# A change to a kernel

A Trainium2 kernel in Tile. Each change is traced through the code before it is run; then its result is given, and at the end why.

## The inputs

From the reference program:

~~~python
D_MODEL = 1024
BATCH = 1
SEQ = 256
DEPTH = 2
CHUNK = 64
HEAD_DIM = 64
SWA_HEADS = 8
SWA_KV_HEADS = 2
SWA_GROUP = SWA_HEADS // SWA_KV_HEADS
SWA_WINDOW = 128
SWA_WIN_CHUNKS = (SWA_WINDOW + CHUNK - 1) // CHUNK
RWKV_HEADS = 4
RWKV_W_RANK = 64
RWKV_A_RANK = 64
RWKV_G_RANK = 128
RWKV_GN_EPS = 64e-5
FOX_HEADS = 4
FOX_BLOCK = 128
DSA_HEADS = 4
IDX_HEADS = 4
IDX_DIM = 64
DSA_TOPK_MAX = 256
DSA_BLOCK = 128
D_FF = 2816
N_EXPERTS = 8
TOP_K = 2
D_FF_EXPERT = 1408
N_DENSE = (DEPTH + 1) // 2
N_MOE = DEPTH // 2
N_BRANCHES = 4
DN_ALPHA = (2 * DEPTH) ** 0.25
DN_BETA = (8 * DEPTH) ** -0.25
LN_EPS = 1e-5
ATTN_SCALE = HEAD_DIM ** -0.5
IDX_SCALE = IDX_DIM ** -0.5
IDX_W_SCALE = IDX_HEADS ** -0.5
SWA_Q = SWA_HEADS * HEAD_DIM
SWA_KV = SWA_KV_HEADS * HEAD_DIM
RWKV_W = RWKV_HEADS * HEAD_DIM
FOX_W = FOX_HEADS * HEAD_DIM
DSA_W = DSA_HEADS * HEAD_DIM
MIX_WIDTHS = (SWA_Q, RWKV_W, FOX_W, DSA_W)
MIX_WIDTH = SWA_Q + RWKV_W + FOX_W + DSA_W
D_IN = sum(IN_GROUPS)
def setup_inputs(seed=0):
    out = dict(first_inputs(seed))
    for name, value in second_inputs(seed + 1).items():
        if name != "x":
            out[name + "_2"] = value
    return out
def setup_inputs(seed=0):
    import zlib
    import numpy as np
    out = dict(_drawn_inputs(seed))
    spreads = {}
    factors = {'swa_sinks': 8.0,
     'rwkv_w_up': 8.0,
     'rwkv_a0': 7.995,
     'rwkv_k_k': 8.0,
     'rwkv_k_a': 3.975,
     'rwkv_gn_g': 4.98,
     'rwkv_gn_b': 7.933,
     'gate_bias': 3.769,
     'router_b': 4.769,
     'b_mod_2': 2.89,
     'norm_mix_2': 8.0,
     'moba_q_norm_2': 8.0,
     'moba_k_norm_2': 8.0,
     'moba_out_norm_2': 8.0,
     'diff_q_norm_2': 8.0,
     'diff_k_norm_2': 8.0,
     'diff_lambda_2': 4.545,
     'diff_subln_2': 8.0,
     'norm_ffn_2': 7.114}
    for name, (base, spread) in spreads.items():
        noise = np.random.default_rng([zlib.crc32(name.encode()), seed]).standard_normal(out[name].shape)
        drawn = base * np.exp(spread * noise) if base else spread * noise
        out[name] = __import__('jax').numpy.asarray(drawn.astype(out[name].dtype))
    for name, factor in factors.items():
        out[name] = (out[name] * factor).astype(out[name].dtype)
    return out
~~~

## The kernel

This version passes the check below. Parts that the changes do not touch are left out, as marked.

~~~python
import math
from contextlib import ExitStack
import numpy as np
import concourse.bass as bass
import concourse.tile as tile
from concourse import mybir
F32 = mybir.dt.float32
F32R = mybir.dt.float32r
I32 = mybir.dt.int32
U8 = mybir.dt.uint8
AF = mybir.ActivationFunctionType
OP = mybir.AluOpType
# ... lines 13 to 15 left out
P = 128
S = 256
NT = 2
DM = 1024
KT = DM // P
DEPTH = 2
HD = 64
ALPHA = (2 * DEPTH) ** 0.25
# ... lines 24 to 29 left out
NE = 8
NEG = -1.0e30
KAPPA = -0.5 * math.exp(-0.5)
ROPE_THETA = 500000.0
C_RWKV, C_FOX, C_DSA, C_GATE = 768, 1792, 2564, 3272
# ... lines 35 to 47 stand in the diff
    def __init__(self, srcs, k, n):
        self.srcs, self.k, self.n = srcs, k, n
def units(w, rows, cols, kk):
# ... lines 51 to 53 left out
    while r < rows[1]:
        k = min(kk, (rows[1] - r) // P)
        srcs, o = [], 0
        for a, b in cols:
            srcs.append((w[r : r + k * P, a:b], o))
            o += b - a
        out.append(Unit(srcs, k, n))
        r += k * P
    return out
# ... lines 63 to 74 stand in the diff
            for ap, c0 in u.srcs:
# ... lines 76 to 81 stand in the diff
        if self.si < self.di and self.si - self.dn < WB:
            u = self.us[self.si]
            w = u.k * u.n
            raw = self.raw.pop(self.si)
# ... lines 86 to 92 stand in the diff
            self.load()
    def take(self, n):
        r = []
        for _ in range(n):
            while self.si <= self.ti:
# ... lines 98 to 103 stand in the diff
    def done(self):
        self.dn = self.ti
class Lazy:
    def __init__(self, K):
        self.K, self.d = K, {}
    def __getitem__(self, i):
        if i not in self.d:
            self.d[i] = self.K.b2(dt=F32R)
        return self.d[i]
class Model:
    ENG = {"EngineType.PE": "PE", "EngineType.DVE": "DVE", "EngineType.Activation": "ACT",
           "EngineType.Pool": "POOL", "EngineType.SP": "SP"}
    def __init__(self):
        self.free = {"PE": 0.0, "DVE": 0.0, "ACT": 0.0, "POOL": 0.0, "SP": 0.0}
# ... lines 118 to 130 stand in the diff
        if eng == "ACT":
            return 210 + 0.98 * n if op == "Activation" else 170 + 0.86 * n
        if op in ("Memset", "Iota"):
            return 100 + 0.85 * n
# ... lines 135 to 160 stand in the diff
            if self.transposing:
                ns = 109
        else:
            ns = self.cost(eng, op, n) + (90 if eng == "DVE" else 190) * (len(outs) > 1)
        t = self.free[eng]
        for a in ins:
            t = max(t, self.w.get(a, 0.0))
        for a in outs:
            t = max(t, self.r.get(a, 0.0))
            if eng != "PE":
                t = max(t, self.w.get(a, 0.0) - lag)
        self.free[eng] = end = t + ns
# ... lines 173 to 175 left out
        for a in ins:
            self.r[a] = max(self.r.get(a, 0.0), end)
        for a in outs:
            self.w[a] = end + lag
# ... lines 180 to 186 stand in the diff
        self.tc, self.nc, self.i, self.out = tc, tc.nc, ins, out
        self.hook = self.model.note
# ... lines 189 to 193 left out
        self.wp = pool("wp", bufs=2)
        self.sp = pool("sp", bufs=2)
        self.bp = pool("bp", bufs=1)
        self.pp = pool("pp", bufs=4, space=PSUM)
# ... lines 198 to 200 left out
        self.xp = None
        self.nraw = 0
# ... lines 203 to 208 stand in the diff
        self.n += 1
        kw = {} if bufs is None else {"bufs": bufs}
        if hasattr(self, "acct"):
            b = int(np.prod(shape[1:])) * (1 if dt == U8 else 4)
            k = {id(self.cp): "cp", id(self.wp): "wp", id(self.sp): "sp", id(self.bp): "bp"}.get(id(pool), "?")
            self.acct[k, tag] = max(self.acct.get((k, tag), 0), b * (bufs or (2 if k == "sp" else 1)))
# ... lines 215 to 221 stand in the diff
        return self.model.free["PE"]
    @clock.setter
    def clock(self, t):
        self.model.free["PE"] = t
    def c(self, shape, tag, dt=F32):
        return self.t(self.cp, list(shape), tag, dt)
    def s(self, shape, tag, dt=F32, bufs=None):
        pool = self.s1 if tag in STACK1 else self.sp
        return self.t(pool, list(shape), tag, dt, bufs)
    def raw(self):
        n = self.nraw % (RAWB + (RAWX if self.xp else 0))
        self.nraw += 1
        if n < RAWB:
            return self.t(self.wp, [P, 1024], "raw", bufs=RAWB)
        return self.t(self.xp, [P, 1024], "raw", bufs=RAWX)
    def more_raw(self):
        self.es1.close()
        self.xp = self.es.enter_context(self.tc.tile_pool(name="xp", bufs=1))
        self.nraw = RAWB
    def b2(self, shape=(P, 2, S), dt=F32):
        return self.t(self.bp, list(shape), "b2", dt, bufs=B2)
    def acc(self):
        return self.t(self.pp, [P, 512], "acc")
    def sm(self):
        return self.t(self.pp, [P, 512], "sm")
    def mark(self, name):
        if hasattr(self, "marks"):
            self.marks.append((int(self.nc.get_next_instruction_name().split("-")[1]), name))
# ... lines 250 to 254 left out
    def tr(self, out, in_, ident):
        self.model.transposing = True
        r = self.nc.tensor.transpose(out, in_, ident)
        self.model.transposing = False
        return r
    def spawn(self, gen, name):
        b = Bg(gen, name)
        b.ready = self.clock
        self.bgs.append(b)
        return b
    def advance(self, b):
        self.mark(b.name)
# ... lines 267 to 294 stand in the diff
        self.mark(self.main)
    def acquire(self, what, n):
        while self.free[what] < n:
            yield 300
        self.free[what] -= n
    def release(self, what, n):
        self.free[what] += n
    def phase(self, name):
        self.main = name
# ... lines 304 to 307 left out
    def mm_w(self, ps, w, x, start, stop):
        (wh, wl), (xh, xl) = w, x
        self.mm(ps, wh, xh, start, False)
        self.mm(ps, wh, xl, False, False)
        self.mm(ps, wl, xh, False, stop)
    def mm_x(self, ps, x, w, start, stop):
        (wh, wl), (xh, xl) = w, x
        self.mm(ps, xh, wh, start, False)
        self.mm(ps, xh, wl, False, False)
        self.mm(ps, xl, wh, False, stop)
    def consts(self):
# ... lines 319 to 323 left out
        cmp = lambda tag, op: nc.vector.tensor_scalar(getattr(self, tag), jp[:, :P], 0.0, None, op0=op)
# ... lines 325 to 331 left out
        self.onesr = self.c([P, P], "onesr", F32R)
        nc.vector.tensor_copy(self.onesr, self.ones)
# ... lines 334 to 348 left out
        self.slots = self.c([P, P], "slots")
        nc.gpsimd.iota(self.slots, pattern=[[1, P]], base=0, channel_multiplier=0,
                       allow_small_or_imprecise_dtypes=True)
# ... lines 352 to 382 left out
    def rows_to_cols(self, rows, tag):
# ... lines 384 to 388 left out
        o, at = 0, []
# ... lines 390 to 394 left out
        ps = self.sm()
# ... lines 396 to 399 left out
    def layer_consts(self, l, L):
# ... lines 401 to 405 left out
        c, at = yield from self.rows_to_cols(rows, f"cols{l}")
        L.update(mu=c[:, at[0] : at[0] + 8], kk=c[:, at[3] : at[3] + 2], rk=c[:, at[5] : at[5] + 2])
# ... lines 408 to 414 left out
        L.update(w0h=h[:, 0:2], a0h=h[:, 2:4], gbh=h[:, 4:36], kah=h[:, 36:38], ka1=h[:, 38:40])
# ... lines 416 to 426 left out
        L.update(wa=wa, gu=gu, gn=gn, sinks=sk[:, :8], fb=sk[:, 8:])
# ... lines 428 to 451 left out
    def cols_T(self, ps, us, c, xT):
        for u, (wh, wl) in enumerate(us):
            for k in range(4):
                xh, _ = self.xk(xT, u * 4 + k)
# ... lines 456 to 458 left out
        for u, (wh, wl) in enumerate(us):
            for k in range(4):
                _, xl = self.xk(xT, u * 4 + k)
# ... lines 462 to 465 left out
        ps = self.acc().rearrange("p (a b) -> p a b", a=2)
# ... lines 467 to 477 left out
        ps = [[self.acc() for _ in range(2)] for _ in range(NT)]
# ... lines 479 to 503 left out
    def ln_stats(self, z, eps):
        nc = self.nc
        bs = self.s([P, 2, 6], "ln_bs")
# ... lines 507 to 526 left out
    def rms_apply(self, x, h, st, rows):
        nc = self.nc
        for n in range(2):
            nc.vector.scalar_tensor_tensor(h[n], x[n], st[:, 2:3], rows[0][n], op0=OP.mult, op1=OP.mult)
            eng = nc.vector if n else nc.gpsimd
            eng.tensor_add(h[n], h[n], rows[1][n])
    def normed_T(self, update, stats, apply, src, after):
        nc = self.nc
        xT = self.new_xT()
        lows = []
# ... lines 537 to 567 left out
        ps = self.sm()
# ... lines 569 to 571 left out
    def soft_max(self, ps, masks, sink=None):
# ... lines 573 to 611 left out
        ps = [self.scores(*qk[h]) for h in range(2)]
# ... lines 613 to 627 left out
        ps = self.sm()
# ... lines 629 to 658 left out
    def mix(self, ps, mu):
        nc = self.nc
        raw = self.s([P, 2, S + 1], "mixraw", bufs=1)
# ... lines 662 to 669 left out
    def mixer(self, l, xT, lc, L, before_out):
        nc = self.nc
        self.phase("in_V")
        V = [self.b2((P, 456)) for _ in range(NT)]
        for t, ps in enumerate(self.nat_chunk(xT, 456)):
            nc.scalar.copy(V[t], ps)
        self.join(lc)
        mu = L["mu"]
# ... lines 678 to 683 left out
        side = {1: self.spawn(self.rwkv(l, lo, k0, rr, vv, L, oh, ol), "rwkv")}
# ... lines 685 to 690 left out
        side[2] = self.spawn(self.fox(fq, fk, V, L, oh, ol), "fox")
# ... lines 692 to 694 left out
        kx = [self.b2() for _ in range(2)]
# ... lines 696 to 698 left out
        dq = self.b2()
        nc.scalar.mul(dq, self.pair_T(xT), 0.125)
        side[3] = self.spawn(self.dsa(qi, kx, dq, V, oh, ol), "dsa")
        del qi, dq
        sq = [self.b2() for _ in range(2)]
        for c in range(2):
            nc.scalar.mul(sq[c], self.pair_T(xT), 0.125)
        side[0] = self.spawn(self.swa(sq, kx, V, L, oh, ol), "swa")
        del sq, kx, V
        gt, mt, mh, ml = {}, {}, [], []
        off = (0, 4, 6, 8, 10)
        nb = 0
        for what, b in PLAN:
            self.phase(f"{what}{b}")
# ... lines 713 to 719 stand in the diff
                continue
            self.join(side[b])
            nb += 1
            rows = range(off[b], off[b + 1])
            ws = self.W.take(len(rows))
            for c in range(4):
                ps = self.acc().rearrange("p (a b) -> p a b", a=2)
                for j in range(2):
                    s = slice(c * 256 + j * P, c * 256 + (j + 1) * P)
                    for r, (wh, wl) in zip(rows, ws):
                        self.mm_w(ps[:, j], (wh[:, 0, s], wl[:, 0, s]), (oh[r // 2][:, r % 2], ol[r // 2][:, r % 2]),
                                  r == rows[0], r == rows[-1])
                if c == 3:
                    self.W.done()
                self.tick()
                g = gt.pop((c, b))
# ... lines 736 to 741 left out
                if nb == 4:
                    mh.append(self.b2(dt=F32R))
                    ml.append(self.b2(dt=F32R))
# ... lines 745 to 747 left out
            for r in sorted({r // 2 for r in rows}):
                oh.d.pop(r), ol.d.pop(r)
        self.phase("w_out")
        before_out()
        return self.out_proj(lambda k: (mh[k // 2][:, k % 2], ml[k // 2][:, k % 2]), KT)
    def swa(self, sq, kx, V, L, oh, ol):
        for pr in range(4):
            g = pr // 2
            qk, vs, sinks = [], [], []
            for h in range(2):
                hp = slice(h * HD, (h + 1) * HD)
                qk.append((sq[pr // 2][hp, pr % 2], kx[0 if h == g else 1][hp, 0]))
                vs.append([V[t][:, g * HD : (g + 1) * HD] for t in range(NT)])
                sinks.append(L["sinks"][:, 2 * pr + h : 2 * pr + h + 1])
            masks = [(self.wmask[:, 0, :P], self.wmask[:, 1])] * 2
            yield from self.attend_pair(qk, masks, sinks, vs,
                                        lambda: (oh[pr // 2][:, pr % 2], ol[pr // 2][:, pr % 2]))
            yield AUTO
    def fox(self, fq, fk, V, L, oh, ol):
        nc = self.nc
        z = self.s([P, NT, 4], "fz")
        e = self.s([P, NT, 4], "fe")
        for t in range(NT):
            nc.vector.tensor_add(z[:, t], V[t][:, 384:388], L["fb"])
# ... lines 772 to 778 left out
        ps = self.sm()
# ... lines 780 to 782 left out
        c = self.s([P, NT, 4], "fc")
        nc.vector.tensor_copy(c, ps[:, :8].rearrange("p (a b) -> p a b", a=2))
        ncol = self.s([P, NT, 4], "fnc")
        nc.vector.tensor_scalar(ncol, c, -1.0, None, op0=OP.mult)
        yield AUTO
        for pr in range(2):
            masks, qk, vs = [], [], []
            for h in range(2):
                n = 2 * pr + h
                ck = self.sm()
# ... lines 793 to 799 stand in the diff
                                               op0=OP.add, op1=OP.add)
                masks.append((mk[:, :P], mk[:, P:]))
                hp = slice(h * HD, (h + 1) * HD)
                qk.append((fq[hp, pr], fk[hp, pr]))
                vs.append([V[t][:, 128 + n * HD : 128 + (n + 1) * HD] for t in range(NT)])
            yield AUTO
            yield from self.attend_pair(qk, masks, None, vs, lambda: (oh[3][:, pr], ol[3][:, pr]))
            yield AUTO
    def dsa(self, qi, kx, dq, V, oh, ol):
        nc = self.nc
        wi = self.s([P, NT, 4], "dwi")
# ... lines 811 to 814 left out
        for t in range(NT):
            nk = (t + 1) * P
            sc = self.s([P, 256], "dsc")[:, :nk]
            for n in range(4):
# ... lines 819 to 822 left out
                rl = self.s([P, 384], "tmp", bufs=3)
                nc.scalar.activation(rl[:, :nk], ps[:, :nk], AF.Relu, scale=0.125)
                if n == 0:
                    nc.vector.tensor_scalar(sc, rl[:, :nk], wi[:, t, 0:1], None, op0=OP.mult)
                else:
# ... lines 828 to 840 stand in the diff
            nc.vector.tensor_scalar(sl[t], scs[t], -3.2e38, NEG, op0=OP.is_gt, op1=OP.mult)
        for pr in range(2):
            qk = []
            for h in range(2):
                hp = slice(h * HD, (h + 1) * HD)
                qk.append((dq[hp, pr], kx[0 if h == 0 else 1][hp, 1]))
            vs = [[V[t][:, 388:452] for t in range(NT)]] * 2
            yield from self.attend_pair(qk, [sl, sl], None, vs, lambda: (oh[4][:, pr], ol[4][:, pr]))
            yield AUTO
    def rwkv(self, l, lo, k0, rr, vv, L, oh, ol):
        nc = self.nc
        wa, gu = L["wa"], L["gu"]
        v4 = lambda x: x.rearrange("p a (t c) -> p a t c", t=NT)
        tw = self.s([P, S], "r_tw", bufs=1)
# ... lines 855 to 863 left out
        for j in range(2):
            nc.scalar.activation(tz[:, j], zw[:, j], AF.Tanh, bias=L["w0h"][:, j : j + 1], scale=0.5)
            nc.scalar.activation(ta[:, j], za[:, j], AF.Tanh, bias=L["a0h"][:, j : j + 1], scale=0.5)
        kk = self.b2()
        for j in range(2):
            nc.vector.tensor_scalar(kk[:, j], k0[:, j], L["kk"][:, j : j + 1], None, op0=OP.mult)
# ... lines 870 to 878 left out
        mid = self.s([P, 2, NT, 1], "r_mid")
# ... lines 880 to 883 left out
        nc.scalar.activation(px, ct, AF.Exp, scale=KAPPA)
        nc.scalar.activation(ip, ct, AF.Exp, scale=-KAPPA)
# ... lines 886 to 900 left out
        B, K = ta, k0
# ... lines 902 to 904 left out
        nc.vector.tensor_mul(v4(K), v4(kp), ip[:, :, :, 1:])
        fac = self.s([P, 2], "r_fac", bufs=1)
        nc.vector.tensor_mul(fac, px[:, :, 0, P], ip[:, :, 1, 0])
        rk = q
        for j in range(2):
            nc.vector.scalar_tensor_tensor(rk[:, j], rr[:, j], L["rk"][:, j : j + 1], kp[:, j], op0=OP.mult, op1=OP.mult)
        sg = self.s([P, S], "r_tw", bufs=1)
        nc.scalar.activation(sg, lo[:, 1], AF.Tanh, scale=0.5)
# ... lines 913 to 920 left out
        if not hasattr(self, "lev"):
# ... lines 922 to 931 left out
        for n, src in enumerate((B, K)):
# ... lines 933 to 938 left out
        for t in range(NT):
            for n in range(4):
# ... lines 941 to 945 left out
                self.mm(ps[:, :256], B[hp, j, t * P : (t + 1) * P], ar, True, True)
                self.mm(ps[:, 256:], K[hp, j, t * P : (t + 1) * P], ar, True, True)
# ... lines 948 to 954 stand in the diff
            nc.sync.dma_start(M[n * 8 : (n + 1) * 8], zd[n].rearrange("(b w) -> b w", b=8)[:, : 16 * P]
                              .rearrange("b (r c) -> b r c", r=16)[:, :, :16])
# ... lines 957 to 960 left out
        pr = self.s([HD, 16, 16], "r_X", bufs=4)
        for r in range(1, 16):
            o = pr[:, :r, :r]
            nc.vector.tensor_tensor(o, tm[:, :r, 0, :r].rearrange("p k c -> p c k"),
# ... lines 965 to 971 stand in the diff
        cm = self.s([P, 8, 2, 16], "r_X", bufs=4)
        nc.sync.dma_start(cm.rearrange("p s f c -> p s (f c)"),
# ... lines 974 to 986 left out
        for v in range(3):
            b, last = 16 << v, v == 2
            half = lambda ap, e: ap.rearrange("p (n e b) -> p n e b", e=2, b=b)[:, :, e]
            Xs = {}
            for (t, j), T in Tt.items():
                n = HD if last else P
                px_ = self.sm()[:, : 2 * n].rearrange("p (a b) -> p a b", a=2)
                for h in range(2):
                    self.mm(px_[:, h], Z[t, 2 * j + h][:, 0], T[:, 0, h, :n], True, True)
# ... lines 996 to 1002 stand in the diff
                for h in range(2):
                    if last:
# ... lines 1005 to 1008 left out
                if last:
                    nc.vector.tensor_copy(T[:HD, 1, :, HD:], pu[:HD, 1])
                else:
                    for f in range(2):
# ... lines 1013 to 1019 stand in the diff
        for t in range(NT):
            r1s, sas = [], []
            for j in range(2):
# ... lines 1023 to 1029 left out
                r1 = self.s([P, P], "r_r1")
                nc.scalar.copy(r1, p1[:, :P])
                r1s.append(r1)
            yield AUTO
            for j in range(2):
# ... lines 1035 to 1037 left out
                sa = self.s([P, P], "r_sa")
                nc.scalar.copy(sa, p2[:, :P])
                sas.append(sa)
# ... lines 1041 to 1061 left out
            ys = self.s([P, 256], "r_ys")
            nc.scalar.copy(ys, py)
            bs = self.s([P, 4, 6], "r_bs")
# ... lines 1065 to 1099 left out
    def ffn(self, xT, before_out):
# ... lines 1101 to 1169 left out
    def load_router(self):
        nc, i = self.nc, self.i
        raw = self.s([P, KT, NE], "rt_w", bufs=1)
        nc.sync.dma_start(raw, i["router_w"][0].rearrange("(k p) e -> p k e", p=P))
        rb = self.s([P, NE], "rt_b", bufs=1)
        nc.sync.dma_start(rb, bcast(i["router_b"][0:1], NE))
        w = self.s([P, KT, 2 * NE], "rt_wh", F32R, 1)
        self.split(w[:, :, :NE], w[:, :, NE:], raw)
        self.router = w, rb
# ... lines 1179 to 1182 left out
        ps = self.sm()
# ... lines 1184 to 1209 left out
        ps = self.sm()
# ... lines 1211 to 1272 left out
    def experts(self, D, cwr, xn, W, last=None):
# ... lines 1274 to 1347 left out
        for e in range(NE + 1):
# ... lines 1349 to 1360 left out
            if last and e % 2 == 1 and e < NE - 1:
                xg[e // 2 + 1] = self.gather(D, xn, e // 2 + 1)
            if e < NE:
                cols(e, 2)
                if e == NE - 1:
                    hidden_T()
                    if last:
                        last()
        return y
    def moe(self, box, xd, rows, pre, mod, gains):
        nc = self.nc
        self.phase("route")
        xT = box.pop()
        pre.clear()
        x = box.pop()
        xn = [[[self.b2((P, 512), F32R) for _ in range(2)] for _ in range(NT)] for _ in range(2)]
# ... lines 1377 to 1385 left out
        def last():
            box.append(self.load_x(xd))
            pre["rows"] = self.load_rows(mod[1:2], mod[0:1], own=True)
            pre["rows1"] = self.load_rows(*rows)
            self.join(gains)
        y = self.experts(D, cwr, xn, self.W, last)
        z = box.pop()
# ... lines 1393 to 1396 left out
        n = nc.values_load(cnt[0:1, 0:1], min_val=0, max_val=S)
        with self.tc.If(n > P):
            x2 = self.load_x(xd)
            xn = [[[self.b2((P, 512), F32R) for _ in range(2)] for _ in range(NT)] for _ in range(2)]
            for t in range(NT):
                for n in range(2):
# ... lines 1403 to 1446 stand in the diff
            q = HD if m in norm else 0
            r = self.b2((HD + 1, 512))
            c = slice(m * DM + n * 512, m * DM + (n + 1) * 512)
# ... lines 1450 to 1463 stand in the diff
            r = r[q : q + 1]
            if q:
                nc.vector.scalar_tensor_tensor(r, ps[q : q + 1], 1.0, r, op0=OP.add, op1=OP.mult)
# ... lines 1467 to 1486 stand in the diff
        iv = self.s([P, 8], "rp_iv", bufs=1)
        for k in range(8):
# ... lines 1489 to 1518 left out
    def gains(self, l, G):
        nc, i = self.nc, self.i
        g = self.s([P, 2, 256], "gn", bufs=1).rearrange("p a b -> p (a b)")[:, : 5 * HD].rearrange("p (a b) -> p a b", a=5)
        for n, k in enumerate(("moba_q_norm_2", "moba_k_norm_2", "moba_out_norm_2", "diff_q_norm_2", "diff_k_norm_2")):
# ... lines 1523 to 1541 left out
        G.update(mq=g[:, 0], mk=g[:, 1], mo=g[:, 2], dq=g[:, 3], dk=g[:, 4], sub=sub, nlam=lam[:, 2:3])
# ... lines 1543 to 1550 left out
    def nat_chunk(self, xT, n=512):
        us = self.W.take(4)
        out = []
        for t in range(NT):
            s = slice(t * P, (t + 1) * P)
            ps = self.acc()[:, :n]
            for g, (wh, wl) in enumerate(us):
                for j in range(2):
                    xh, _ = self.xk(xT, 2 * g + j)
# ... lines 1560 to 1563 left out
            for g, (wh, wl) in enumerate(us):
                for j in range(2):
                    _, xl = self.xk(xT, 2 * g + j)
# ... lines 1567 to 1594 left out
        ps = self.sm().rearrange("p (a b) -> p a b", a=4)
# ... lines 1596 to 1634 left out
    def wait_for(self, *bs):
        while not all(b.over for b in bs):
            yield 500
    def moba(self, qT, kT, mv, G, oh, ol):
# ... lines 1639 to 1665 left out
        yield from self.wait_for(*subs)
        yield from self.out_norm(u, den, 8, G["mo"], HD, oh, ol)
    def diff(self, qT, kT, dv, G, oh, ol):
# ... lines 1669 to 1704 left out
        yield from self.wait_for(*subs)
        yield from self.out_norm(u, den, 4, G["sub"], P, oh, ol)
    def layer2(self, l, xT, G, before_out):
# ... lines 1708 to 1717 left out
        def qk(g, name):
            o = [self.b2() for _ in range(2)]
            xs = nat()
            return o, [self.spawn(self.qk_norm(xs[t], g, o, t), name) for t in range(NT)]
        def after(bs, gen):
            yield from self.wait_for(*bs)
            yield from gen
        dq, b0 = qk(G["dq"], "dq")
        dk, b1 = qk(G["dk"], "dk")
        dv = nat()
        d = self.spawn(after(b0 + b1, self.diff(dq, dk, dv, G, oh2, ol2)), "diff")
        mq, b2 = qk(G["mq"], "mq")
        mk, b3 = qk(G["mk"], "mk")
        mv = nat()
        m = self.spawn(after(b2 + b3, self.moba(mq, mk, mv, G, oh, ol)), "moba")
        self.phase("join2")
        self.join(d)
        self.phase("w_out2")
        before_out()
        def rest():
            self.join(m)
# ... lines 1739 to 1741 left out
        return self.out_proj(aT, KT, tail=4, split_at=(4, rest))
    def build(self):
# ... lines 1744 to 1749 left out
        self.W = Stream(self, us)
        self.W.limit = end_moe
        self.phase("start")
        x = self.load_x(i["x"][0])
        self.W.load(4)
        L = {}
        lc = self.spawn(self.layer_consts(0, L), "consts")
        self.advance(lc)
        self.consts()
        none = lambda *a: None
        xT = self.normed_T(none, none, none, lambda t: x[t], none)
        del x
# ... lines 1762 to 1768 stand in the diff
            def f():
                pre["x"] = self.load_x(xd)
                pre["rows"] = self.load_rows(*rows)
            return f
        def lnr(l, n):
            return i["ln_g"][l, n : n + 1], i["ln_b"][l, n : n + 1]
        def xdram():
            return self.t(self.dp, [S, DM], "xd", bufs=2)
        def post(ps, new_xd):
            self.phase("ln")
            x, rows = pre["x"], pre["rows"]
# ... lines 1780 to 1786 left out
        ps = self.mixer(0, xT, lc, L, ahead(xd, *lnr(0, 0)))
        del xT
        xd = xdram()
        _, xT = post(ps, xd)
        self.phase("ffn")
        lc = self.spawn(self.layer_consts(1, L), "consts")
        rope = self.spawn(self.rope_tables(), "rope")
        ps = self.ffn(xT, ahead(xd, *lnr(0, 1)))
        del xT
# ... lines 1796 to 1806 stand in the diff
        box = [x, xT]
        del x, xT
        x = self.moe(box, xd, lnr(1, 1), pre, mod, gains)
        self.W.limit = len(us)
        self.W.load()
        rows1 = pre["rows1"]
        st = [self.ln_stats(x[t], LN_EPS) for t in range(NT)]
        for t in range(NT):
            self.ln_apply(x[t], st[t], rows1)
        update = none
        for l in range(DEPTH):
            for half in range(2):
# ... lines 1819 to 1821 left out
                rows = pre["rows"]
                hs = [[self.b2((P, 512)) for _ in range(2)] for _ in range(NT)]
                xT = self.normed_T(update, lambda t: self.rms_stats(x[t], hs[t]),
                                   lambda t, st: self.rms_apply(x[t], hs[t], st, rows), lambda t: hs[t],
                                   lambda t: self.store_x(xd, x, t))
# ... lines 1827 to 1832 stand in the diff
                        pre["rows"] = self.load_rows(mod[r + 4 : r + 5], mod[r + 3 : r + 4], own=True)
                if half == 0:
# ... lines 1835 to 1840 stand in the diff
                    self.join(gains)
                del xT
                x = pre["x"]
                def update(t, ps=ps, x=x):
                    for n in range(2):
                        g = self.b2((P, 512))
                        nc.vector.tensor_mul(g, ps[t][n], pre["g"][n])
# ... lines 1848 to 1854 left out
_INS = ["x", "w_in", "swa_sinks", "rwkv_mu", "rwkv_w0", "rwkv_w_up", "rwkv_a0", "rwkv_a_up", "rwkv_g_up", "rwkv_k_k",
        "rwkv_k_a", "rwkv_r_k", "rwkv_gn_g", "rwkv_gn_b", "fox_f_bias", "gate_bias", "w_branch", "w_out", "ln_g",
        "ln_b", "ffn_w1", "ffn_w3", "ffn_w2", "router_w", "router_b", "exp_w1", "exp_w3", "exp_w2", "c_2",
        "positions_2", "w_mod_2", "b_mod_2", "norm_mix_2", "w_in_2", "moba_q_norm_2", "moba_k_norm_2",
        "moba_out_norm_2", "diff_q_norm_2", "diff_k_norm_2", "diff_lambda_2", "diff_subln_2", "w_out_2",
        "norm_ffn_2", "w_gate_2", "w_up_2", "w_down_2"]
def kernel(**inputs):
    import concourse.bacc as bacc
    from concourse.bass_utils import run_bass_kernel_spmd
    nc = bacc.Bacc("TRN2", target_bir_lowering=False, num_devices=1, dynamic_dma_scratch_size=4096)
    arrays, aps = {}, {}
    for name in _INS:
        a = np.ascontiguousarray(inputs[name])
        arrays[f"in_{name}_dram"] = a
        aps[name] = nc.dram_tensor(f"in_{name}_dram", a.shape, mybir.dt.from_np(a.dtype), kind="ExternalInput").ap()
    out = nc.dram_tensor("out_0_dram", (1, S, DM), F32, kind="ExternalOutput").ap()
# ... lines 1871 to 1874 left out
~~~

## The check

Each version is built for the chip and then run in the instruction-level simulator with its race detector on. The run must end, and the outputs must be finite and agree with the reference within bounds. A version can fail by a data race, a semaphore race, a deadlock, NaN or inf, wrong values, a read of memory that it has not written, or a refusal by the build. The simulator fills memory that was never written with NaN and refuses most reads of bytes that still belong to an earlier tile. Tile gives a tile its slot at its first write; tiles of one tag take their slots in the order in which the code first writes them, while other ready work may be reordered; a deadlock over slots is found when the kernel is built.

## Change 1, to the kernel above

~~~diff
--- before.py
+++ after.py
@@ -35,13 +35,18 @@
 RAWB = 4
 RAWX = 5
 WB = 6
-B2 = 40
-AUTO = "auto"
-MODS = 2700
-LEAD = 0.0
+B2 = 41
+AUTO, NEXT, CHAIN = "auto", "next", "chain"
+MODS = 1600
+CHAINS = ("rwkv", "fox", "dsa", "swa", "moba", "diff", "dq", "dk", "mq", "mk")
+MODS_IN = ("gates1", "branch0", "branch1", "w_out", "ffn", "ffn2")
+LEAD = 2000.0
+SLACK = 300.0
+AHEAD = 4
+BACKLOG = 1500.0
 PLAN = (("gates", 2), ("gates", 3), ("branch", 2), ("gates", 0), ("branch", 3), ("gates", 1), ("branch", 0), ("branch", 1))
-STACK1 = ("m_raw", "m_acc", "m_nm", "m_bm", "r_X", "r_ys", "mixraw", "dsc", "dsel", "r_tw", "r_sa", "r_r1", "r_S",
-          "dm8", "dwi", "fz", "fnc", "fe", "fc", "r_mv", "r_rs", "r_mid", "r_fac", "m_th", "r_bs")
+STACK1 = ("fmask", "gate", "r_X", "r_ys", "mixraw", "dsc", "dsel", "r_tw", "r_sa", "r_r1", "r_S",
+          "dm8", "dwi", "fz", "fnc", "fe", "fc", "r_mv", "r_rs", "r_mid", "r_fac", "r_bs")
 def bcast(row, n):
     return row.to_broadcast([P, n])
 class Unit:
@@ -63,12 +68,12 @@
 class Stream:
     def __init__(self, K, us):
         self.K, self.us = K, us
-        self.raw, self.w = {}, {}
+        self.raw, self.w, self.lows = {}, {}, []
         self.di = self.si = self.ti = self.dn = 0
         self.limit = len(us)
     def load(self, n=10**6):
         K, nc = self.K, self.K.nc
-        while self.di < min(self.limit, n) and self.di - self.si < RAWB + (RAWX if K.xp else 0):
+        while self.di < min(self.limit, n) and self.di - self.si + len(self.lows) < RAWB + (RAWX if K.xp else 0):
             u = self.us[self.di]
             raw = K.raw()
             rv = raw[:, : u.k * u.n].rearrange("p (k n) -> p k n", k=u.k)
@@ -76,6 +81,9 @@
                 nc.sync.dma_start(rv[:, :, c0 : c0 + ap.shape[1]], ap.rearrange("(k p) m -> p k m", p=P))
             self.raw[self.di] = raw
             self.di += 1
+    def low(self):
+        if self.lows:
+            self.K.nc.vector.tensor_sub(*self.lows.pop())
     def pump(self):
         K, nc = self.K, self.K.nc
         self.load()
@@ -86,7 +94,8 @@
             wh = K.t(K.wp, [P, 1024], "wh", F32R, bufs=WB)
             wl = K.t(K.wp, [P, 1024], "wl", F32R, bufs=WB)
             nc.scalar.copy(wh[:, :w], raw[:, :w])
-            nc.vector.tensor_sub(wl[:, :w], raw[:, :w], wh[:, :w])
+            self.low()
+            self.lows.append((wl[:, :w], raw[:, :w], wh[:, :w]))
             v = "p (k n) -> p k n"
             self.w[self.si] = (wh[:, :w].rearrange(v, k=u.k), wl[:, :w].rearrange(v, k=u.k))
             self.si += 1
@@ -98,6 +107,8 @@
                 at = self.si
                 self.pump()
                 assert self.si > at, "the weights in use leave no room"
+            if self.si == self.ti + 1:
+                self.low()
             r.append(self.w.pop(self.ti))
             self.ti += 1
         return r
@@ -118,13 +129,16 @@
         self.w, self.r, self.rings = {}, {}, {}
         self.dma = 0.0
         self.piece = 0.0
-        self.transposing = False
+        self.transposing, self.on = False, True
     def tile(self, key, name, bufs):
-        ring = self.rings.setdefault(key, [])
+        ring, _ = self.rings.setdefault(key, ([], bufs))
         if len(ring) >= bufs:
             old = ring[-bufs]
             self.r[name] = max(self.r.get(old, 0.0), self.w.get(old, 0.0))
         ring.append(name)
+    def busy(self, tag, n):
+        ring, bufs = self.rings.get(tag, ((), 0))
+        return max([self.r.get(t, 0.0) for t in ring[-bufs:][:n]] + [self.w.get(t, 0.0) for t in ring[-bufs:][:n]] + [0.0])
     def cost(self, eng, op, n):
         if eng == "DVE":
             return (6.5 if op == "Reciprocal" and n > 16 else 1.12) * n + 155
@@ -135,26 +149,24 @@
         return 200 + 190 * n if n <= 16 else 60 + 2.5 * n
     def note(self, inst):
         eng = self.ENG.get(str(inst.engine))
-        if eng is None:
+        if eng is None or not self.on or not all(hasattr(x, "bass_ap") for x in inst.outs):
             return
         op = str(inst.opcode)
         size = lambda x: math.prod(c for _, c in x.ap[1:])
-        pat = [x for x in (*inst.ins, *inst.outs) if hasattr(x, "memref")]
+        pat = [x for x in (*inst.ins, *inst.outs) if hasattr(x, "bass_ap")]
         if not pat:
             return
         n = max(size(x) for x in pat)
-        ins = [x.memref for x in inst.ins if hasattr(x, "memref")]
-        outs = [x.memref for x in inst.outs if hasattr(x, "memref")]
+        ins = [x.bass_ap.tensor.name for x in inst.ins if hasattr(x, "bass_ap")]
+        outs = [x.bass_ap.tensor.name for x in inst.outs if hasattr(x, "bass_ap")]
         dma, lag = 0, 80
         if "DMA" in op:
             dma = 4 * min(math.prod(c for _, c in x.ap) for x in pat)
             ns, lag = 350 if eng == "SP" else 700, 2000
         elif eng == "PE":
             lag = 150
-            x = inst.ins[0]
             n = size(inst.outs[0])
-            f32r = "float32r" in str(inst.ins[1].dtype)
-            if f32r:
+            if "float32r" in str(inst.ins[0].dtype):
                 ns = 0.4535 * n + 1 if n >= 256 else 213
             else:
                 ns = 426 if n <= 32 else max(214, n / 0.6)
@@ -180,7 +192,7 @@
         self.piece = max(self.piece, end + lag)
 class Bg:
     def __init__(self, gen, name):
-        self.gen, self.name, self.ready, self.over = gen, name, 0.0, False
+        self.gen, self.name, self.ready, self.done, self.over = gen, name, 0.0, 0.0, False
 class Kern:
     def __init__(self, tc, ins, out, dbg=None):
         self.model = Model()
@@ -203,6 +215,7 @@
         self.es.enter_context(tc.manual_schedule())
         self.n = 0
         self.bgs = []
+        self.hold, self.idle, self.rows_done = False, False, 0
         self.W = None
         self.free = {"prob": 4, "pT": 2}
     def t(self, pool, shape, tag, dt=F32, bufs=None):
@@ -215,7 +228,7 @@
         r = pool.tile(shape, dt, tag=tag, name=f"{tag}_{self.n}", **kw)
         n = bufs or (4 if pool is self.pp else 1 if pool in (self.cp, self.dp) else 2)
         if tag != "b2":
-            self.model.tile((id(pool), tag), r.tensor.name, n)
+            self.model.tile(tag if pool is self.pp else (id(pool), tag), getattr(r, "tensor", r).name, n)
         return r
     @property
     def clock(self):
@@ -267,28 +280,39 @@
         try:
             self.model.piece = 0.0
             n = next(b.gen)
-            b.ready = max(self.clock, self.model.piece - LEAD) if n == AUTO else self.clock + (n or 0)
+            b.done = max(b.done, self.model.piece)
+            if n in (AUTO, CHAIN):
+                b.ready = max(self.clock, b.done - (LEAD if n == CHAIN else 0.0))
+                b.done = 0.0
+            else:
+                b.ready = max(b.ready + n, self.clock) if n and n != NEXT else self.clock
         except StopIteration:
             b.over = True
             self.bgs.remove(b)
     def tick(self, mark=None):
-        if self.W:
+        f = self.model.free
+        if self.W and (self.W.si - self.W.ti < AHEAD or max(f["DVE"], f["ACT"]) < self.clock + BACKLOG):
             self.W.pump()
         moved = False
         for _ in range(64):
-            r = [b for b in self.bgs if b.ready <= self.clock]
-            if not r:
+            full = self.model.busy("sm", 2) > self.clock + SLACK
+            b = next((b for b in self.bgs if b.ready <= self.clock and not (full and b.name in CHAINS)), None)
+            if not b:
                 break
-            for b in r:
-                self.advance(b)
+            self.advance(b)
             moved = True
         if moved:
             self.mark(self.main)
-    def join(self, *bs):
-        while not all(b.over for b in bs):
+    def pause_mods(self):
+        self.hold = True
+    def drain(self, mods):
+        self.join(until=lambda: self.idle and not [b for b in self.bgs if b.name == "modrow"])
+    def join(self, *bs, until=None):
+        while not (until() if until else all(b.over for b in bs)):
             b = min(self.bgs, key=lambda b: b.ready)
-            if b.ready > self.clock:
-                self.clock = b.ready
+            at = max(b.ready, self.model.busy("sm", 2) if b.name in CHAINS else 0.0)
+            if at > self.clock:
+                self.clock = at
                 if self.W:
                     self.W.pump()
             self.advance(b)
@@ -713,7 +737,8 @@
             if what == "gates":
                 for c in range(4):
                     ps = self.pair_T(xT)
-                    g = gt[c, b] = self.b2()
+                    g = self.s([P, 2, S], "gate", bufs=4) if b in (PLAN[0][1], PLAN[3][1]) else self.b2()
+                    gt[c, b] = g
                     for j in range(2):
                         n = b * KT + 2 * c + j
                         nc.scalar.activation(g[:, j], ps[:, j], AF.Tanh, bias=L["gbh"][:, n : n + 1], scale=0.5)
@@ -793,7 +818,7 @@
                 for t in range(NT):
                     self.mm(ck[:, t * P : (t + 1) * P], ncol[:, t, n : n + 1].to_broadcast([P, P]),
                             self.ident, True, True)
-                mk = self.s([P, 384], "tmp", bufs=3)
+                mk = self.s([P, 384], "fmask", bufs=2)
                 nc.vector.scalar_tensor_tensor(mk[:, :P], ck[:, :P], c[:, 0, n : n + 1], self.cmask[:, P:],
                                                op0=OP.add, op1=OP.add)
                 nc.vector.scalar_tensor_tensor(mk[:, P:], ck[:, :256], c[:, 1, n : n + 1], self.cmask,
@@ -828,13 +853,14 @@
                     nc.vector.scalar_tensor_tensor(sc, rl[:, :nk], wi[:, t, n : n + 1], sc, op0=OP.mult, op1=OP.add)
             nc.gpsimd.memset(sc[:HD, nk - HD : nk], -3.0e38)
             scs.append(sc)
-            yield AUTO
+            yield NEXT
+        yield AUTO
         for r in range(8):
             for t in range(NT):
                 m8 = self.s([P, 8], "dm8", bufs=4)
                 nc.vector.max(m8, scs[t])
                 nc.vector.match_replace(scs[t], m8, scs[t], -3.3e38)
-            yield AUTO
+            yield CHAIN
         sel = self.s([P, 384], "dsel", bufs=1)
         sl = [sel[:, :P], sel[:, P:]]
         for t in range(NT):
@@ -948,7 +974,7 @@
                 nc.vector.copy_predicated(z, self.m4, ps.rearrange("p (a b) -> p a b", a=4))
                 Z[t, n] = z
                 nc.sync.dma_start(zd[t * 4 + n, : P * P].rearrange("(r c) -> r c", r=P), z[:, 0])
-                yield AUTO
+                yield NEXT
         yield AUTO
         M = self.s([HD, 16, 16], "r_X", bufs=4)
         for n in range(8):
@@ -965,7 +991,7 @@
                                     M[:, :r, r].unsqueeze(1).to_broadcast([HD, r, r]), op=OP.mult)
             nc.vector.tensor_reduce(tm[:, r, 0, :r], o, op=OP.add, axis=AX.X)
             if r % 4 == 3:
-                yield AUTO
+                yield CHAIN
         nc.vector.tensor_copy(tm[:, :, 1], tm[:, :, 0].rearrange("p r c -> p c r"))
         td = self.t(self.dp, [HD, 512], "td", bufs=2)
         nc.sync.dma_start(td, tm.rearrange("p r f c -> p (r f c)"))
@@ -996,7 +1022,8 @@
                 X = self.s([P, 2, P], "r_X", bufs=4)
                 nc.scalar.copy(X[:, :, :n], px_)
                 Xs[t, j] = X
-                yield AUTO
+                yield NEXT
+            yield AUTO
             for (t, j), T in Tt.items():
                 X = Xs[t, j]
                 pu = self.sm()[:, :256].rearrange("p (a b c) -> p a b c", a=2, b=2)
@@ -1013,7 +1040,7 @@
                         half2 = lambda ap: ap.rearrange("p h (n e b) -> p h n e b", e=2, b=b)[:, :, :, f]
                         nc.vector.copy_predicated(half2(T[:, f]), half2(self.lev[v][:, f]),
                                                   pu[:, f].rearrange("p h (n b) -> p h n b", b=b))
-                yield AUTO
+                yield NEXT
             yield AUTO
         st = self.s([P, 2, P], "r_S", bufs=1)
         nc.gpsimd.memset(st, 0.0)
@@ -1403,44 +1430,57 @@
                     self.split(xn[0][t][n], xn[1][t][n], x2[t][n])
             D = self.dispatch(sel, pos, P)
             touch = self.s([P, 8], "touch", bufs=1)
-            for r in pre["rows1"]:
+            for r in (*pre["rows1"], (self.cc, self.onesr)):
                 for a in r:
                     nc.vector.tensor_copy(touch, a[:, :8])
             main, self.W = self.W, None
+            self.model.on = False
             y = self.experts(D, cwr, xn, Stream(self, self.moe_units()))
             self.W = main
+            self.model.on = True
             for t in range(NT):
                 for n in range(2):
                     nc.vector.tensor_add(z[t][n], z[t][n], y[t][n])
         return z
-    def mods(self, mod):
+    def cond(self):
         nc, i = self.nc, self.i
         cc, _ = yield from self.rows_to_cols([i["c_2"].rearrange("o (k p) -> (o k) p", p=P)], "ccol")
         th = self.s([P, KT], "m_th", bufs=1)
         nc.scalar.activation(th, cc, AF.Tanh, scale=0.5)
         nc.vector.tensor_scalar(th, th, 0.5, 0.5, op0=OP.mult, op1=OP.add)
         nc.vector.tensor_mul(cc, cc, th)
+        self.cc = cc
+    def mods(self, mod, first):
+        nc, i = self.nc, self.i
+        yield from self.wait_for(first)
+        yield from self.cond()
+        cc = self.cc
         norm = {1: i["norm_mix_2"], 4: i["norm_ffn_2"]}
-        order = [(l, m * DM + n * 512, k) for l in range(DEPTH) for m in range(6) for n in range(2)
-                 for k in range(0, KT, 2)]
+        order = [(l, m * DM + n * 512, k) for l in range(DEPTH) for m in range(6) for n in range(2) for k in range(KT)]
         raws = []
         def ahead():
-            if order:
+            while order and len(raws) < (3 if order[0][2] > 2 else 2) and not (self.hold and order[0][2] == 0):
                 l, o, k = order.pop(0)
-                raws.append(self.s([P, 2, 512], "m_raw", bufs=2))
-                w = i["w_mod_2"][l][k * P : (k + 2) * P, o : o + 512]
-                nc.gpsimd.dma_start(raws[-1], w.rearrange("(k p) m -> p k m", p=P))
-        def steps(l, m, n, w):
-            o = m * DM + n * 512
-            a = w["a"] = self.s([P, 512], "m_acc", bufs=2)
+                raws.append(self.b2((P, 512)))
+                nc.sync.dma_start(raws[-1], i["w_mod_2"][l][k * P : (k + 1) * P, o : o + 512])
+        def steps(w):
+            self.idle = not raws
+            while self.main not in MODS_IN or self.hold:
+                yield 700
+            self.idle = False
             for k in range(KT):
-                if k % 2 == 0:
-                    w["raw"] = raws.pop(0)
+                while self.model.free["POOL"] > self.clock + 2900:
+                    yield 700
+                if not raws:
                     ahead()
-                r = w["raw"][:, k % 2]
-                nc.scalar.activation(r if k else a, r, AF.Copy, scale=cc[:, k : k + 1])
+                    yield AUTO
+                r = raws.pop(0)
+                nc.scalar.activation(r, r, AF.Copy, scale=cc[:, k : k + 1])
                 if k:
-                    nc.gpsimd.tensor_add(a, a, r)
+                    nc.gpsimd.tensor_add(w["a"], w["a"], r)
+                else:
+                    w["a"] = r
+                ahead()
                 yield MODS
         def finish(l, m, n, w):
             a = w["a"]
@@ -1450,14 +1490,14 @@
             nc.sync.dma_start(r[:1], i["b_mod_2"][l : l + 1, c])
             if q:
                 nc.sync.dma_start(r[q : q + 1], norm[m][l : l + 1, n * 512 : (n + 1) * 512])
-            yield
-            yield
+            yield AUTO
             nc.gpsimd.tensor_add(a[:1], a[:1], r[:1])
+            yield AUTO
             ah, al = self.b2((P, 512), F32R), self.b2((P, 512), F32R)
             nc.scalar.copy(ah, a)
+            yield AUTO
             nc.gpsimd.tensor_sub(al, a, ah)
-            yield
-            yield
+            yield AUTO
             ps = self.sm()
             self.mm(ps[: q + 1], self.onesr[:, : q + 1], ah, True, False)
             self.mm(ps[: q + 1], self.onesr[:, : q + 1], al, False, True)
@@ -1467,20 +1507,14 @@
             else:
                 nc.scalar.copy(r, ps[:1])
             nc.sync.dma_start(mod[l * 6 + m : l * 6 + m + 1, n * 512 : (n + 1) * 512], r)
-        ahead()
-        yield 4000
-        last = None
+            self.rows_done = l * 12 + m * 2 + n + 1
         for l in range(DEPTH):
             for m in range(6):
                 for n in range(2):
                     w = {}
-                    for k, y in enumerate(steps(l, m, n, w)):
-                        if last and k >= 2:
-                            next(last, None)
-                        yield y
-                    last = finish(l, m, n, w)
-        for _ in last:
-            yield 3000
+                    yield from steps(w)
+                    last = self.spawn(finish(l, m, n, w), "modrow")
+        yield from self.wait_for(last)
     def rope_tables(self):
         nc, i = self.nc, self.i
         inv = np.float32(ROPE_THETA) ** (-np.arange(0, 16, 2, dtype=np.float32) / np.float32(16))
@@ -1762,7 +1796,7 @@
         self.W.pump()
         self.W.pump()
         mod = self.t(self.dp, [2 * 6, DM], "mod", bufs=1)
-        mods = self.spawn(self.mods(mod), "mods")
+        mods = self.spawn(self.mods(mod, lc), "mods")
         xd = i["x"][0]
         pre = {}
         def ahead(xd, *rows):
@@ -1796,11 +1830,13 @@
         xd = xdram()
         _, xT = post(ps, xd)
         more = ahead(xd, *lnr(1, 0))
-        ps = self.mixer(1, xT, lc, L, lambda: (more(), self.load_router()))
+        ps = self.mixer(1, xT, lc, L, lambda: (more(), self.load_router(), self.pause_mods()))
         del xT
         xd = xdram()
         x, xT = post(ps, xd)
-        self.join(mods, rope)
+        self.join(rope)
+        self.drain(mods)
+        assert self.rows_done >= 12
         self.more_raw()
         G = {}
         gains = self.spawn(self.gains(0, G), "gains")
@@ -1827,6 +1863,9 @@
                 del hs
                 last = l == DEPTH - 1 and half == 1
                 def before(xd=xd, r=r, last=last):
+                    if r == 6:
+                        self.join(mods)
+                    assert r != 3 or self.rows_done >= 16
                     pre["x"] = self.load_x(xd)
                     (pre["g"],) = self.load_rows(mod[r + 2 : r + 3])
                     if not last:
@@ -1835,6 +1874,7 @@
                     ps = self.layer2(l, xT, G, before)
                 else:
                     self.phase("ffn2")
+                    self.hold = False
                     if not last:
                         gains = self.spawn(self.gains(l + 1, G), "gains")
                     ps = self.ffn(xT, before)
~~~

### Trace

1. Hunks in order.
 - Constants: `B2` 40→41, `MODS` 2700→1600, `LEAD` 0.0→2000.0, new `NEXT`, `CHAIN`, `CHAINS`, `MODS_IN`, `SLACK`, `AHEAD`, `BACKLOG`. `STACK1` loses the `m_*` tags and gains `fmask` and `gate`.
 - `Stream`: the `tensor_sub` that makes `wl` is deferred through `lows`, and the load cap counts `lows`.
 - `Model`: rings also carry `bufs`, `busy` is new, names come from `bass_ap`, and there is an `on` switch.
 - `Bg`, `advance`, `tick`, `join`, `drain`, `pause_mods`: interleaving only.
 - `mixer`: gates of branches 2 and 0 go to tag `gate`, 4 slots.
 - `fox`: masks go to `fmask`, 2 slots.
 - `dsa`, `rwkv`: other yields.
 - `moe`: the touch list gains `cc` and `onesr`; the model is off inside the `If`.
 - `mods`: `m_raw` and `m_acc` become `b2` tiles, loads move to the sync queue, and rows finish in spawned `modrow` generators.
 - `build`: hold, drain, join and assertions.

2. Can a deferred `wl` be read before it is written? `pump` copies `wh` of unit si, issues the older low, appends its own and increments `si`, so `lows` holds at most one entry, that of unit si-1. In `take`, with ti=0 and si=1, `si == self.ti + 1` calls `low()` before the pop. With ti=0 and si=3, the pending entry belongs to unit 2, and units 0 and 1 are already written. At ti=2, si=3 the low is issued. For the last unit of the limit, si stays at the limit and ti+1 equals it, so `lows` ends empty. Every `wl` is written in program order before its matmul.

3. Raw slots. Before `more_raw`, loading needs `di - si + len(lows) < 4`. With one low pending, di-si reaches 3, so three raws plus the pending one occupy four slots. The next raw is allocated only after another pump has issued the old low. In `take`, di==si gives 0+1<4, so a load always happens and the assertion is not starved. After `more_raw`, `nraw = RAWB` begins with the five xp slots; raws left in wp number at most four and are reached again only after those five. The cap of 9 includes the low. No slot is asked for while its holder's reader lies later in program order.

4. The stream inside the `If`. The main stream stops at `W.limit = end_moe`, and its last `take` empties `lows`, so no subtraction is left across the branch. The second stream has its own `lows` and takes all its units. `tick` with `self.W` None skips the pump through `if self.W and`.

5. The touch line. `self.cc` is set by `cond` before any row can finish. `assert self.rows_done >= 12` comes before `moe`, so the name exists. `cc[:, :8]` has KT=8 columns, and `onesr` is F32R, 128 wide. Copying F32R into the F32 `touch` tile on VectorE in SBUF breaks no operand rule. Writers of both tiles precede it.

6. Closed pool. `more_raw` closes es1. Afterwards mods still runs in ffn2. It uses `b2`, `sm` and `onesr`; `m_th`, no longer in `STACK1`, comes from `sp` and is written only in `cond`. `gate` and `fmask` appear only in `mixer` and `fox`, whose two calls end before that. No allocation from the closed pool is visible.

7. `gate` with four slots. `PLAN[0][1]` is 2 and `PLAN[3][1]` is 0. gates 2 writes four tiles; branch 2 pops each at `g = gt.pop((c, b))`; then gates 0 takes four more. Does branch 2 keep g alive, for instance as `mt[c]`? If `mt[c]` were the g tile itself, gates 0 would wait for slots freed only in branch 1, and the tensor queue behind it would close a cycle. Lines 736 to 741 are left out, so this cannot be settled. The choice of exactly branches 2 and 0 fits a g that dies in its branch, but that is no proof. It stays an open hang risk.

8. `fmask`: each pair allocates two, and `yield from self.attend_pair` consumes them before pr=1 allocates again. Two slots suffice. The four `X` tiles of `r_X` have the same lifetimes as before; only yields moved. `dsc` and `dm8` are likewise unaffected in program order.

9. mods data flow. Each raw is a fresh `b2` loaded on sync, scaled in place by ScalarE, and either becomes `w["a"]` or is added by GpSimd. Tile orders these. In `finish`, the bias add, the copy to `ah`, the subtraction and the two matmuls follow one another in the same generator. `a` is captured by `w` per row, and a new dict is made each row. GpSimd touches only SBUF. Values are the same sums in the same k order.

10. `b2` pressure. Live tiles from mods: two or three raws ahead and the one being added, the current row's `a`, and, while a row finishes, its own `a` with r, ah and al. Against that, one gate set of 4 leaves `b2` and one slot is added. Total occupancy depends on omitted code, so no sum can be formed. The mod rows are excluded from `moe` by the drain.

11. Can `drain` spin forever? `idle = not raws` is set once on entering `steps`. Run of prefetch: after k=4 raws are 5,6,7; after k=5 they are 6,7; after k=6 they are 7 and next row's 0; after k=7 they are 0,1. If hold is set at or before k=5, `order[0][2] == 0` blocks prefetch, raws is empty at the next entry and idle becomes True. If hold falls after k=6's prefetch, the next entry has raws present, idle is False and the loop never ends. The window is about a quarter of a row, or an entry already waiting on the phase name. Which case occurs is decided by the deterministic timing model, not shown in full.

12. `self.join(mods)` at r==6 happens with main `w_out2`, which is not in `MODS_IN`. Rows not yet begun when l=0's ffn2 ends would spin there. At most eight rows remain if the r=3 assertion is met just at its bound, and ffn2 must host them. Again it depends on modelled time.

13. Polling. A numeric yield gives `max(b.ready + n, clock)`, so waiting generators advance past the clock within two polls; `tick` is bounded by 64 and `join` moves the clock. With `model.on` False the clock stands still, but mods only yields 700 in that phase. `busy("sm", 2)` reads the key that `t` now registers by tag for `pp`. No livelock arises from this.

14. Space: s1 loses `m_raw` 8 KiB and `m_acc` 4 KiB, and gains `gate` 8 KiB and `fmask` 3 KiB; `bp` gains 2 KiB. Growth is about 1 KiB; the total is not formable.

15. Weighing: no race or unwritten read was found. The riskiest new access is the matmul reading the deferred `wl`, closed by `if self.si == self.ti + 1: self.low()`. What remains are hang risks through the unseen `gate` lifetime, `b2` occupancy and the timing-dependent drain. The forecast is a pass, with deadlock or hang as the chief alternative.

Verdict before the run: it passes the check (chance of passing: 62 in 100).

### Result

The version passed the check.

## Why change 1 passed

A near version deadlocked:

~~~text
DeadlockException: Deadlock detected!
Tile raw_667_3611 (needed by I-3612, InstDMACopy from kernel.py::81) is waiting for a slot of tag 'raw' of pool 'wp' (bufs=4); all of that tag's slots are held by raw_649_3534, raw_656_3561, raw_660_3583, raw_664_3599.
If the tiles on a line above must be live at the same time, raise bufs= for their tag or give some of them another tag.
  line 1913, in kernel: with tile.TileContext(nc) as tc:
~~~

From that version to this one (the hunks that bear on the fault; 13 others are left out):

~~~diff
--- before.py
+++ after.py
@@ -74,5 +74,5 @@
     def load(self, n=10**6):
         K, nc = self.K, self.K.nc
-        while self.di < min(self.limit, n) and self.di - self.si < RAWB + (RAWX if K.xp else 0):
+        while self.di < min(self.limit, n) and self.di - self.si + len(self.lows) < RAWB + (RAWX if K.xp else 0):
             u = self.us[self.di]
             raw = K.raw()
~~~

The place that could most easily break is the `raw` ring of four slots. `pump` now defers `tensor_sub` through `self.lows`, so a unit whose `si` has moved on still holds its raw tile until a later `low()`.

In the near version `load` admitted work while `self.di - self.si < RAWB`. With one low pending, four newer raws plus the old one make five tiles for four slots. The fifth DMA is issued before the subtraction that frees its slot. `pump` can also load and then skip its `if`, leaving that subtraction for much later.

The message shows exactly this ring: `raw_667_3611` waits, and `raw_649_3534`, `raw_656_3561`, `raw_660_3583` and `raw_664_3599` hold all four slots. The rest of the cycle is not named. Likely, VectorE work ahead of the late subtraction needs a sync-queue DMA issued behind the blocked one. The near version had the looser cap throughout and got as far as `raw_667`, which fits this.

This version adds `+ len(self.lows)`, so three newer raws plus one low fill the four slots and the next DMA comes only after `low()`. The kernel before change 1 was protected because it issued the subtraction inside the same `pump`. The deciding rule, that a slot is not reused until its last reader is done, comes from the code and the message.

On a chip. No chip run of this version is shown, and a pass in the simulator leaves that open.

The trace in hindsight. The forecast was right. Step 3 decided it: three raws plus the pending one are four, and the cap counts `lows`. Step 2 closed the order of `wl` before its matmul. One clause of step 3 is too narrow: it says that the next raw comes only after another `pump` has issued the old low, but `take` can issue that low itself, and the next `load` may then admit a raw first. The slot count is unaffected. 

Steps 7 and 10 rested on left-out lines; the pass settles that the `gate` and `b2` slots suffice in this build. Steps 11 and 12 recount correctly: after k=6 the prefetch holds 7 and 0, and at most 24-16=8 rows remain. The pass shows that the modelled times avoid both hangs here, nothing more general. Both conditional hangs remain in the passing code. Step 14's growth recounts to -12+11+2=1 KiB for the tags it names.

To carry over. When the last read of a staged tile is deferred, check that the prefetch limit still counts the tile whose reader is pending, including on a call that loads and then issues no deferred read.
